# A change to a kernel

A Trainium2 kernel in raw Bass. Each change is traced through the code before it is run; then its result is given, and at the end why.

## The inputs

From the reference program:

~~~python
D_MODEL = 1024
BATCH = 1
SEQ = 512
DEPTH = 1
GRID_W = 64
CTX_LEN = 256
N_MOD = 6
DIFF_HEADS = 4
DIFF_DH = 64
DIFF_VD = 2 * DIFF_DH
ATTN_WIDTH = DIFF_HEADS * DIFF_VD
HY_WIDTH = D_MODEL - ATTN_WIDTH
HY_ORDER = 2
HY_DIRS = 2
HY_EMB_DIM = 33
HY_BANDS = (HY_EMB_DIM - 1) // 2
HY_FILTER_ORDER = 64
HY_DECAY_TARGET = 1e-2
HY_FAST_DECAY_PCT = 0.3
HY_SLOW_DECAY_PCT = 1.5
Q_COLS = DIFF_HEADS * 2 * DIFF_DH
K_COLS = Q_COLS
V_COLS = ATTN_WIDTH
HY_COLS = (HY_ORDER + 1) * HY_WIDTH
IN_COLS = Q_COLS + K_COLS + V_COLS + HY_COLS
MIX_WIDTH = ATTN_WIDTH + HY_WIDTH
D_FF = 2816
SHORT_CONV = 3
ROPE_BASE = 10000.0
QBLOCK = 128
EPS = 1e-6
F32 = jnp.float32
MEM_LEN = 256
MIX_WIDTH_2 = D_MODEL
HGRN_WIDTH = MIX_WIDTH_2 // 2
MLSTM_WIDTH = MIX_WIDTH_2 - HGRN_WIDTH
HGRN_HEADS = 4
HGRN_HEAD_DIM = HGRN_WIDTH // HGRN_HEADS
MLSTM_HEADS = 4
MLSTM_HEAD_DIM = MLSTM_WIDTH // MLSTM_HEADS
CONV_WIDTH = 5
XATTN_HEADS = 4
XATTN_HEAD_DIM = D_MODEL // XATTN_HEADS
CHUNK = 64
def setup_inputs(seed=0):
    out = dict(first_inputs(seed))
    for name, value in second_inputs(seed + 1).items():
        if name != "x":
            out[name + "_2"] = value
    return out
def setup_inputs(seed=0):
    import zlib
    import numpy as np
    out = dict(_drawn_inputs(seed))
    spreads = {}
    factors = {'norm_mix': 8.0,
     'norm_ffn': 8.0,
     'lam_q1': 8.0,
     'lam_k1': 8.0,
     'lam_q2': 3.715,
     'lam_k2': 24.747,
     'subln': 8.0,
     'hy_conv_b': 8.0,
     'hy_freq': 8.0,
     'hy_norm': 8.0,
     'ffn_conv_b': 8.0,
     'norm_xattn_2': 8.0,
     'norm_mem_2': 7.825,
     'hgrn_norm_2': 2.779,
     'mlstm_conv_b_2': 8.0,
     'mlstm_norm_2': 3.15,
     'norm_mlp_2': 6.518}
    for name, (base, spread) in spreads.items():
        noise = np.random.default_rng([zlib.crc32(name.encode()), seed]).standard_normal(out[name].shape)
        drawn = base * np.exp(spread * noise) if base else spread * noise
        out[name] = __import__('jax').numpy.asarray(drawn.astype(out[name].dtype))
    for name, factor in factors.items():
        out[name] = (out[name] * factor).astype(out[name].dtype)
    return out
~~~

## The kernel

This version passes the check below. Parts that the changes do not touch are left out, as marked.

~~~python
import math
from contextlib import ExitStack
import concourse.bass as bass
from concourse import mybir
import numpy as np
F32 = mybir.dt.float32
I32 = mybir.dt.int32
ALU = mybir.AluOpType
ACT = mybir.ActivationFunctionType
AX = mybir.AxisListType.X
P = 128
D = 1024
L = 512
CTX = 256
MEM = 256
KD = D // P
NT = L // P
HEADS = 4
# ... lines 19 to 22 left out
HC = HW // P
# ... lines 24 to 26 left out
D_FF2 = 4 * D
# ... lines 28 to 33 left out
XD = D // XH
# ... lines 35 to 61 left out
def job_plan():
# ... lines 63 to 108 left out
    for n, kind in enumerate(slabs2):
# ... lines 110 to 123 left out
    for h in range(HEADS):
        j += [f"br_{h}_{d}" for d in "fb"] + [f"g_{h}_{t}" for t in range(NT)]
        if h:
            j += [f"norm_mo_{h - 1}"]
# ... lines 128 to 135 stand in the diff
        if n < XH * NT:
            j += [f"xs_{n // NT}_{n % NT}"]
        if n >= 2:
            j += [f"xt_{(n - 2) // NT}_{(n - 2) % NT}"]
# ... lines 140 to 163 left out
def slab_plan():
# ... lines 165 to 174 left out
    s += [("out2", n, f"out2_{4 * n + 3}") for n in range(2)]
    s += [("xk", n, f"xkt_{n}_1") for n in range(2)] + [("xv", n, f"xv_{n}_1") for n in range(2)]
    s += [("xq", n, f"xq_{4 * n + 3}") for n in range(2)]
    s += [("xo", n, f"out3_{4 * n + 3}") for n in range(2)]
    for q in range(MQ):
        s += [(kind, n, f"{kind}_{4 * n + 3}") for kind in ("mup", "mdown") for n in (2 * q, 2 * q + 1)]
    return {(k, n): (i, last) for i, (k, n, last) in enumerate(s)}, [x for x in s]
SPLIT_KINDS = ("k", "v", "q", "out", "up", "down", "out2", "xk", "xv", "xq", "xo", "mup", "mdown")
FB_SPLIT = 1
IN2_SPLIT = 3
def split_plan(slab_list):
    return {k: i for i, k in enumerate([(k, n) for k, n, _ in slab_list
                                        if k in SPLIT_KINDS or (k == "in2" and n < IN2_SPLIT) or (k, n) == ("hy", 0)])}
def operand_plan():
    rest = [(n, k) for n in ("hx1", "hc", "mix", "ffn", "hx", "mix2", "mem", "xa", "ao", "mlp") for k in range(KD)]
    return {k: i for i, k in enumerate(rest)}
def norm_plan():
# ... lines 192 to 195 left out
    n += [(f"norm_ho_{h}", 1) for h in range(HEADS)] + [(f"norm_mo_{h}", 1) for h in range(HEADS)]
    n += [("norm_mem", KD), ("norm_xa", KD), ("norm_mlp", KD), ("norm_fin", KD)]
    out, at = {}, 0
    for name, k in n:
        out[name] = (at, k)
        at += k
    return out
def transform_tables():
    def turns(a, b, parts):
        return math.pi * (np.outer(a, b) % (2 * parts)) / parts
# ... lines 206 to 217 left out
def two_blocks(nc, io, out_dram):
    tables = {n: nc.inline_tensor(v, name="table_" + n).ap() for n, v in transform_tables().items()}
    jobs = job_plan()
    slabs, slab_list = slab_plan()
    norms = norm_plan()
    split_no = split_plan(slab_list)
    operand_no = operand_plan()
    NJ = len(jobs)
    with ExitStack() as ctx:
# ... lines 227 to 234 left out
        W = sb("weight_slots", [P, 2, 4096])
        W_lo = nc.alloc_sbuf_tensor_at("weight_slots_lo", [P, 2, 4096], R32, offset=nc.sbuf_base - 4 * 2 * 4096)
# ... lines 237 to 261 left out
        def parts(name, a, n):
            return nc.alloc_sbuf_tensor_at(name, [P, n, 512], R32, offset=arena_at + 4 * 512 * a)[:]
        def tile(a):
            return arena[:, a, :]
        def words(a, n):
            k = -(-n // 512)
            return arena[:, a:a + k, :].rearrange("p a b -> p (a b)")[:, 0:n]
# ... lines 269 to 276 left out
        Zdft = words(4, 2 * 1024).rearrange("p (t f) -> p t f", t=2)
        Bdft = words(8, 8 * 256).rearrange("p (f t) -> p f t", f=8)
        folded = words(12, 4 * 512).rearrange("p (c d t) -> p c d t", c=HC, d=2)
        ctxT = words(66, KD * CTX).rearrange("p (k t) -> p k t", k=KD)
# ... lines 281 to 289 left out
        w4 = words(46, 2048)
        kall = words(46, HEADS * KEYS).rearrange("p (m t) -> p m t", m=HEADS)
        qT = tiles(52, 4)
        hc = words(52, KD * CTX).rearrange("p (k t) -> p k t", k=KD)
        delta = words(56, 2048)
# ... lines 295 to 310 left out
        abuf = [words(8 + 3 * i, 2 * KEYS).rearrange("p (m t) -> p m t", m=2) for i in range(2)]
        obuf = tile(14)
        lam_in = words(80, 4 * DH).rearrange("p (a d) -> p a d", a=4)
        lam_prod = words(81, 2 * DH).rearrange("p (a d) -> p a d", a=2)
        x = tiles(70, 8)
        W_hi = parts("weights_hi", 0, 16).rearrange("p (s a) c -> p s (a c)", s=2)
        W_hi_in = {kind: parts("weights_hi_" + kind, a, 8).rearrange("p a c -> p (a c)")
                   for kind, a in (("k", 8), ("q", 62), ("v", 8), ("hy", 62))}
        hx1_lo, hx1_hi = parts("hx1_lo", 70, 8), parts("hx1_hi", 0, 8)
        hc_lo, hc_hi = (parts(n, a, 4).rearrange("p a c -> p (a c)").rearrange("p (k t) -> p k t", k=KD)
                        for n, a in (("hc_lo", 52), ("hc_hi", 78)))
        mix_lo, mix_hi = parts("mix_lo", 62, 8), parts("mix_hi", 46, 8)
        xn, xn_lo, xn_hi = tiles(48, 8), parts("xn_lo", 48, 8), parts("xn_hi", 58, 8)
        xq_in, xq_lo, xq_hi = tiles(58, 8), parts("xq_lo", 58, 8), parts("xq_hi", 48, 8)
        ff_lo, ff_hi = parts("ff_lo", 16, FFH[0]), parts("ff_hi", 32, FFH[0])
        ffa = [tile(28 + n) for n in range(4)]
        hx = tiles(0, 8)
        hx_hi = parts("hx_hi", 62, 8)
        hx_lo = []
        for a, k in ((40, 4), (78, 2), (82, 2)):
            p_ = parts(f"hx_lo_{a}", a, k)
            hx_lo += [p_[:, n, :] for n in range(k)]
        W_hi_in2 = [parts(f"weights_hi_in2_{a}", a, 8).rearrange("p a c -> p (a c)") for a in (46, 54)]
        q2, kf, kb, Fc, Gc = (words(a, 2048) for a in (8, 12, 16, 20, 24))
        lff, lfb = words(28, 2048), words(32, 2048)
        AB = [(words(28 + 4 * i, 1024), words(30 + 4 * i, 1024)) for i in range(2)]
        S = [words(36 + 5 * i, 2560) for i in range(2)]
        masks_f = words(54, len(LEVELS) * P).rearrange("p (n t) -> p n t", t=P)
        zbuf, ebuf = [tile(36), tile(37)], [tile(38), tile(39)]
        Vh = tiles(46, 4)
        mix2 = tiles(50, 8)
        mq, mk, Vm = tiles(58, 4), tiles(62, 4), tiles(66, 4)
        wgate = words(44, 1024).rearrange("p (k c) -> p k c", k=KD)
# ... lines 344 to 354 left out
        tri = words(40, 2 * P).rearrange("p (d t) -> p d t", d=2)
        mix2_lo, mix2_hi = parts("mix2_lo", 50, 8), parts("mix2_hi", 42, 8)
        memT, hm, kmem = (words(a, KD * MEM).rearrange("p (k t) -> p k t", k=KD) for a in (16, 20, 28))
        hm_lo, hm_hi = (parts(n, a, 4).rearrange("p a c -> p (a c)").rearrange("p (k t) -> p k t", k=KD)
                        for n, a in (("hm_lo", 20), ("hm_hi", 24)))
        vmem = words(32, 2 * D).rearrange("p (t e) -> p t e", t=2)
        qx = tiles(36, 8)
        xk_rows = words(36, 2 * D).rearrange("p (t e) -> p t e", t=2)
        pT = tiles(44, 2)
        pbuf = [tile(46), tile(47)]
        ao_lo, ao_hi = parts("ao_lo", 24, 8), parts("ao_hi", 16, 8)
        sq_lo, sq_hi = parts("sq_lo", 16, MH), parts("sq_hi", 32, MH)
        relu = [tile(a) for a in range(66, 70)]
        rsq = [tile(80), tile(81)]
        psum_full = sem("psum_full")
        psum_free = [sem(f"psum_free{b}") for b in range(8)]
        w_landed = [sem("w_landed0"), sem("w_landed1")]
# ... lines 372 to 376 left out
        def done(eng, name):
            eng.wait_ge(psum_full, jobs[name] + 1)
# ... lines 379 to 385 left out
            eng.wait_ge(sem("ld_" + name), 16)
        w_hi, w_lo = sem("w_hi"), sem("w_lo")
        x_hi, x_lo = sem("x_hi"), sem("x_lo")
        def slab_halves(kind, n):
            words_ = FFH[n // 4] * 256 if kind == "down" else 4096
            s = slabs[kind, n][0] % 2
            return [(s, 0, words_ // 2), (s, words_ // 2, words_)]
        def high(kind, n):
            if kind in W_hi_in:
                return W_hi_in[kind]
            return W_hi_in2[n % 2] if kind == "in2" else W_hi[:, slabs[kind, n][0] % 2, :]
        norm_acc = {"norm_x": 50, "norm_ctx": 51, "norm_hy": 60, "norm_ffn": 80, "norm_mid": 80, "norm_mix2": 81, "norm_mem": 83, "norm_xa": 83, "norm_mlp": 83, "norm_fin": 83}
        norm_names = list(norms)
        sq_list = []
        for name, (first, n) in norms.items():
# ... lines 401 to 416 left out
        def rows(w, c0, n):
            return w[:, c0:c0 + n].rearrange("(k p) c -> p k c", p=P)
        @block.sync
        def _(sp):
            def load(dst, src, name):
                sp.dma_start(dst, src).then_inc(sem("ld_" + name), 16)
# ... lines 423 to 427 left out
            def slot_free(s):
                if s >= 2:
                    done(sp, slab_list[s - 2][2])
            def k8(s):
                return W[:, s % 2, :].rearrange("p (k c) -> p k c", k=KD)
            def put(s, dst, src):
# ... lines 434 to 442 stand in the diff
            slab("mod", 1, io["w_mod"], 512)
            load(delta, io["delta"].partition_broadcast(P), "delta")
            slab("mod", 2, io["w_mod"], 1024)
            load(xin, io["xT"].rearrange("(k p) t -> p k t", p=P), "x")
            slab("mod", 3, io["w_mod"], 1536)
# ... lines 448 to 451 left out
            slab("k", 0, io["w_in"], 512)
            slab("q", 0, io["w_in"], 0)
            slab("v", 0, io["w_in"], 1024)
            for n in range(3):
                slab("hy", n, io["w_in"], 1536 + 512 * n)
            sp.wait_ge(sem("hx1_whole"), KD)
            load(Zdft, tables["dft_z"].rearrange("(t p) f -> p t f", p=P), "dft_z")
            for n in range(8, 12):
                slab("mod", n, io["w_mod"], 512 * n)
            done(sp, f"wt_{HEADS - 1}_{NT - 1}_1")
            load(Bdft, tables["idft_y"].rearrange("(f p) t -> p f t", p=P), "idft")
            for n in range(2):
                slab("out", n, io["w_out"], 512 * n)
            up_v = io["ffn_w_up"].rearrange("(k p) (a c) -> p k a c", p=P, a=2)
            def up_slab(s, n):
                k = k8(s).rearrange("p k (a c) -> p k a c", a=2)
                for a in range(2):
                    src = up_v[:, :, a, 256 * n:256 * n + 256] if isinstance(n, int) else up_v[:, :, a, bass.ds(256 * n, 256)]
                    sp.dma_start(k[:, :, a, :], src).then_inc(w_landed[s % 2], 16)
            down_v = [io["ffn_w_down"][0:P * FFH[0]].rearrange("(k p) c -> p k c", p=P),
                      io["ffn_w_down"][P * FFH[0]:].rearrange("(k p) c -> p k c", p=P)]
            def down_slab(n):
                s, kk = slabs["down", n][0], FFH[n // 4]
                slot_free(s)
                put(s, W[:, s % 2, 0:kk * 256].rearrange("p (k c) -> p k c", k=kk), down_v[n // 4][:, :, 256 * (n % 4):256 * (n % 4) + 256])
            for half in range(2):
                n0, count = FFH[0] // 2 * half, FFH[half] // 2
                s0, j0 = slabs["up", n0][0], jobs[f"up_{4 * n0}"]
                for n in range(2):
                    slot_free(s0 + n)
                    up_slab(s0 + n, n0 + n)
                with sp.Fori(0, count // 2 - 1) as i:
                    for n in range(2, 4):
                        sp.wait_ge(psum_full, j0 + 4 * (n - 1) + 8 * i)
                        up_slab(s0 + n, n0 + n + 2 * i)
                if count % 2:
                    slot_free(s0 + count - 1)
                    up_slab(s0 + count - 1, n0 + count - 1)
                for n in range(4):
                    down_slab(4 * half + n)
            for n in range(9):
                slab("in2", n, io["w_in_2"], 512 * n)
# ... lines 494 to 506 stand in the diff
            with sp.Fori(0, MQ) as q:
                for n in range(4):
                    sp.wait_ge(psum_full, j0 + 4 * (n - 1) + 16 * q)
# ... lines 510 to 512 left out
            for k in range(KD):
                sp.wait_ge(normed, first + k + 1)
                sp.dma_start(out_dram[P * k:P * k + P, :], hx[:, k, :]).then_inc(sem("stored"), 16)
            sp.wait_ge(sem("stored"), 16 * KD)
        @block.tensor
        def _(pe):
# ... lines 519 to 531 left out
            def landed(kind, n):
                s = slabs[kind, n][0]
                pe.wait_ge(w_landed[s % 2], 32 * (s // 2 + 1))
                return W[:, s % 2, :].rearrange("p (k c) -> p k c", k=KD)
            def norm_sum(name, width=L):
                first, n = norms[name]
                ps = begin(name)
                if name in norm_acc:
                    pe.wait_ge(sq_added, sq_count[sq_at[name, n - 2]])
                    mm(ps[:, 0:width], ones[:], tile(norm_acc[name])[:, 0:width], start=True, stop=False)
                    i = sq_at[name, n - 1]
                    pe.wait_ge(sq_ready, i + 1)
                    end(mm(ps[:, 0:width], ones[:], sq[i % 2][:, 0:width], start=False, stop=True))
                    return
                for k in range(n):
                    i = sq_at[name, k]
                    pe.wait_ge(sq_ready, i + 1)
                    ins = mm(ps[:, 0:width], ones[:], sq[i % 2][:, 0:width], start=k == 0, stop=k == n - 1)
                    if k < n - 1:
                        ins.then_inc(sq_used, 1)
                end(ins)
            def product(name, w, m, rhs, width=L, kk=KD):
                ps = begin(name)
                for k in range(kk):
                    ins = mm(ps[:, 0:width], w[:, k, P * m:P * m + P], rhs[:, k, 0:width], start=k == 0, stop=k == kk - 1)
                end(ins)
            def split_slab(kind, n):
                pe.wait_ge(w_lo, 2 * split_no[kind, n] + 2)
                s, _, end_ = slab_halves(kind, n)[1]
                k = end_ // 256 if kind == "down" else KD
                return [w[:, 0:end_].rearrange("p (k c) -> p k c", k=k) for w in (high(kind, n), W_lo[:, s, :])]
            def mm3(ps, lh, ll, rh, rl, start, stop):
                mm(ps, lh, rh, start=start, stop=False)
                mm(ps, lh, rl, start=False, stop=False)
                return mm(ps, ll, rh, start=False, stop=stop)
            seen_parts = [0]
            def operand(name, k):
                if name == "ao":
# ... lines 570 to 583 left out
            def together(banks, wh, wl, x2, ready_hi, ready_lo, done_one, middle=None, at=KD, width=L):
                for k in range(KD):
                    if k == at:
                        middle()
# ... lines 588 to 596 left out
            def first_products(kind, op, x2, width=L, middle=None, at=KD):
                w = split_slab(kind, 0)
                hi, lo = (lambda k, m, w_=w_: w_[:, k, P * m:P * m + P] for w_ in w)
                together([open_bank(f"{kind}_{m}") for m in range(4)], hi, lo, x2,
                         lambda k: pe.wait_ge(x_hi, operand_no[op, k] + 1), lambda k: operand(op, k), end, middle, at, width)
# ... lines 602 to 644 left out
            for n, (o, c, m) in enumerate(SPECTRA):
# ... lines 646 to 653 left out
                if n == 1:
                    modulation_columns(3)
                    norm_sum("norm_x")
            norm_sum("norm_ctx", CTX)
            first_products("k", "hx1", (hx1_hi, hx1_lo))
# ... lines 659 to 798 left out
            def up_jobs(half, u_, i, first=False):
                n0 = FFH[0] // 2 * half
                s, j0 = slabs["up", n0][0] + u_, jobs[f"up_{4 * n0}"]
                pe.wait_ge(w_lo, 2 * (split_no["up", n0] + u_ + 1) + 4 * i)
# ... lines 803 to 894 left out
            for n, kind in enumerate(["hi", "hg", "mq", "mk", "mv", "mo"]):
# ... lines 896 to 909 left out
                if n % 3 == 2:
# ... lines 911 to 923 left out
                    for e in range(2):
                        if last:
                            product(f"{kind}_{2 + e}", w, 2 + e, hx)
                        norm_sum(f"norm_ho_{2 * hp + e}")
# ... lines 928 to 936 left out
            for h in range(HEADS):
# ... lines 938 to 944 left out
                if h:
                    norm_sum(f"norm_mo_{h - 1}")
                for d, c in enumerate("fb"):
                    order = range(NT) if d == 0 else range(NT - 1, -1, -1)
                    for kind in ("num", "den"):
# ... lines 950 to 954 left out
                                evicted(pe, f"g_{h}_{j}")
                            lo, hi = (P * j, L) if d == 0 else (0, P * j + P)
                            lhs = Vm[:, j, P * h:P * h + P] if kind == "num" else ones[:]
                            ins = mm(ps[:, lo:hi], lhs, S2[d][:, j, lo:hi], start=n == 0, stop=n == NT - 1)
# ... lines 959 to 974 stand in the diff
                    token_product(f"xv_{n}_{t}", t, "mem", hm_hi, hm_lo, w)
                if n == 0:
                    for g in range(4):
                        ps = begin(f"xk_{g}")
                        for t in range(2):
                            evicted(pe, f"xkt_{g // 2}_{t}")
                        for i in range(4):
                            m, t = 2 * g + i // 2, i % 2
                            ins = nc.tensor.transpose(ps[:, P * i:P * i + P], xk_rows[:, t, P * m:P * m + P], ident)
                        end(ins)
            first_products("xq", "xa", (xq_hi, xq_lo))
            w_xq = split_slab("xq", 1)
# ... lines 987 to 998 left out
            def out3_high(tiles_):
                w = split_slab("xo", 0)
# ... lines 1001 to 1007 left out
            for n in range(XH * NT + 2):
# ... lines 1009 to 1011 left out
                if n < XH * NT:
# ... lines 1013 to 1017 left out
                    for k in range(2):
                        ins = mm(ps[:, 0:MEM], qx[:, 2 * h + k, P * t:P * t + P], kmem[:, 2 * h + k, :], start=k == 0, stop=k == 1)
# ... lines 1020 to 1026 left out
                if n >= 2:
                    if t == NT - 1:
                        for t in range(NT):
                            evicted(pe, f"xt_{h}_{t}")
                        for e in range(2):
                            ps = begin(f"xo_{h}_{e}")
                            for n_ in range(2):
                                c0 = XD * h + P * e
                                ins = mm(ps[:], vmem[:, n_, c0:c0 + P], pT[:, n_, :], start=n_ == 0, stop=n_ == 1)
                            end(ins)
            out3_high(range(2 * (XH - 1), KD))
            w = split_slab("xo", 0)
# ... lines 1039 to 1043 left out
            w = split_slab("xo", 1)
            for m in range(4):
                split_product(f"out3_{4 + m}", w, m, "ao", (ao_hi, ao_lo))
            norm_sum("norm_mlp")
            s0, j0, w0 = slabs["mup", 0][0], jobs["mup_0"], split_no["mup", 0]
            assert nxt[0] == j0 and MH + KD == 16
            with pe.Fori(0, MQ) as q:
                for n in range(4):
                    s = s0 + n
                    pe.wait_ge(w_lo, 2 * (w0 + n + 1) + 8 * q)
                    wh, wl = (w[:, s % 2, :].rearrange("p (k c) -> p k c", k=KD) for w in (W_hi, W_lo))
# ... lines 1055 to 1072 left out
            norm_sum("norm_fin")
            assert nxt[0] == NJ
        @block.scalar
        def _(act):
            A = nc.scalar.activation
            def copy(out, name, src):
                full(act, name)
                free(A(out, src, ACT.Copy), name)
            def log_exp_tables():
                act.preload_act_table_set("natural_log_exp_and_others")
# ... lines 1083 to 1088 stand in the diff
                f = ACT.Copy if bias is None else ACT.Identity
                A(dst, src, f, **({} if bias is None else {"bias": bias})).then_inc(x_hi, 1)
            def square_tile(name, k, src, width=L, scale=None):
                i = sq_at[name, k]
                if i >= 2:
                    pname, pk, pn = sq_list[i - 2]
                    if pk == pn - 1:
                        done(act, pname)
# ... lines 1097 to 1102 left out
            def norm_squares(name, src, width=L, before=None):
                at = norm_names.index(name)
                if at and name in norm_acc:
                    done(act, norm_names[at - 1])
# ... lines 1107 to 1110 left out
            def norm_factor(name, width=L, features=D):
                first = norms[name][0]
                ps = full(act, name)
                if first:
                    act.wait_ge(normed, first)
                free(A(rstd[:, 0:width], ps[:, 0:width], ACT.Ln, scale=1.0 / features, bias=eps[:]), name)
                evicted(act, name)
                A(rstd[:, 0:width], rstd[:, 0:width], ACT.Exp, scale=-0.5).then_inc(rstd_ready, 1)
            def norm_stat(name, src, width=L, features=D, before=None):
                norm_squares(name, src, width, before)
                norm_factor(name, width, features)
# ... lines 1122 to 1127 left out
            def mod_rows_out(s):
                if s in (2, 3, 8, 9):
                    done(act, f"modc_{s - 2}")
# ... lines 1131 to 1156 left out
            norm_factor("norm_x")
# ... lines 1158 to 1170 left out
            norm_factor("norm_ctx", CTX)
# ... lines 1172 to 1259 left out
            def gelu_tiles(half, i, u_, following):
# ... lines 1261 to 1263 left out
                if following is None:
                    s = slabs["up", n0][0] + u_ + 1
                    act.wait_ge(w_landed[s % 2], 32 * (s // 2 + 1) + 32 * i)
                    for a_, b_ in ((0, 2048), (2048, 4096)):
                        A(W_hi[:, s % 2, a_:b_], W[:, s % 2, a_:b_], ACT.Copy).then_inc(w_hi, 1)
# ... lines 1269 to 1313 left out
            A(r_mix, r_mix, ACT.Ln, scale=1.0 / D, bias=eps[:]).then_inc(sem("mix2_log"), 1)
# ... lines 1315 to 1382 left out
            for n, kind in enumerate(["hi", "hg", "mq", "mk", "mv", "mo"]):
# ... lines 1384 to 1393 left out
                if kind in ("mq", "mk"):
                    if kind == "mq":
                        for m in range(HC):
                            evicted(act, f"hg_{m}")
                            A(mix2[:, m, :], mix2[:, m, :], ACT.Silu).then_inc(sem("gate_ready"), 1)
# ... lines 1399 to 1401 left out
                if n % 3 == 2:
# ... lines 1403 to 1409 left out
                    if hp == 0:
                        for h in range(2):
                            norm_factor(f"norm_ho_{h}", features=P)
            done(act, "ho_3")
# ... lines 1414 to 1420 left out
            for e in range(2):
                projection_out(5, "mo", 2 + e)
                norm_factor(f"norm_ho_{2 + e}", features=P)
# ... lines 1424 to 1430 left out
            for k in range(HC):
                split_x(mix2_hi[:, k, :], mix2[:, k, :])
            def decay(h, d, c):
# ... lines 1434 to 1445 left out
                for n, j in enumerate(order):
                    b = slice(P * j, P * j + P)
                    c0 = 256 + 64 * j + row
                    A(m_diag[d][:, P * n:P * n + P], ps[:, b], ACT.Relu, scale=-1.0, bias=acol[:, c0:c0 + 1]).then_inc(sem("D_relu"), 1)
# ... lines 1450 to 1457 left out
            def head_factor(h):
                norm_squares(f"norm_mo_{h}", lambda k: m_h, before=lambda k: act.wait_ge(sem("mh_ready"), h + 1))
                norm_factor(f"norm_mo_{h}", features=P)
            for h in range(HEADS):
                for d, c in enumerate("fb"):
                    decay(h, d, c)
                if h == 0:
                    for m in range(HC):
                        evicted(act, f"mo_{m}")
                        A(mix2[:, 4 + m, :], mix2[:, 4 + m, :], ACT.Sigmoid).then_inc(sem("gate_ready"), 1)
# ... lines 1468 to 1475 left out
                if h:
                    act.wait_ge(normed, sum(norms[f"norm_mo_{h - 1}"]))
                    split_x(mix2_hi[:, HC + h - 1, :], mix2[:, HC + h - 1, :])
                if h == 1:
                    done(act, "mo_3")
                    split_w("out2", 0)
            head_factor(HEADS - 1)
            act.wait_ge(normed, sum(norms["norm_mo_3"]))
            split_x(mix2_hi[:, KD - 1, :], mix2[:, KD - 1, :])
            split_w("out2", 1)
            loaded(act, "mem")
            norm_stat("norm_mem", lambda k: memT[:, k, :], MEM)
            first, n = norms["norm_mem"]
            for k in range(n):
                act.wait_ge(normed, first + k + 1)
                split_x(hm_hi[:, k, :], hm[:, k, :])
            split_w("xk", 0)
# ... lines 1493 to 1501 stand in the diff
                for t in range(2):
                    copy(vmem[:, t, 512 * n:512 * n + 512], f"xv_{n}_{t}", PS[jobs[f"xv_{n}_{t}"] % 8][:])
                if n == 0:
# ... lines 1505 to 1511 left out
            split_w("xq", 1)
            for m in range(4):
                queries_out(m)
            def probs_out(h, t):
                if h:
                    done(act, f"xo_{h - 1}_1")
                copy(pT[:, :, P * t:P * t + P], f"xt_{h}_{t}",
                     PS[jobs[f"xt_{h}_{t}"] % 8][:, 0:MEM].rearrange("p (j t) -> p j t", j=2))
            for n in range(XH * NT + 3):
                if n < XH * NT:
                    name = f"xs_{n // NT}_{n % NT}"
                    act.wait_ge(sem("xmax"), n + 1)
                    if n >= 2:
                        done(act, f"xt_{(n - 2) // NT}_{(n - 2) % NT}")
                        act.wait_ge(sem("p_ready"), n - 1)
                    ps = full(act, name)
                    A(pbuf[n % 2][:, 0:MEM], ps[:, 0:MEM], ACT.Exp, bias=stat[:, n % 2, 1:2], scale=XD ** -0.5,
# ... lines 1529 to 1538 left out
                if n in (XO_SPLIT_0, XO_SPLIT_1):
                    split_w("xo", int(n == XO_SPLIT_1))
# ... lines 1541 to 1550 left out
            s0 = slabs["mup", 0][0]
            def mlp_part(q, last):
                for n in range(4):
                    if not (last and n == 3):
                        s = s0 + n + 1
                        act.wait_ge(w_landed[s % 2], 32 * (s // 2 + 1) + 64 * q)
                        for a, b in ((0, 2048), (2048, 4096)):
                            A(W_hi[:, s % 2, a:b], W[:, s % 2, a:b], ACT.Copy).then_inc(w_hi, 1)
# ... lines 1559 to 1575 left out
        def _(dve):
# ... lines 1577 to 1589 left out
                        before(k)
                    V.scalar_tensor_tensor(dst(k), src(k), gain(k), rstd[:, 0:width], ALU.mult, ALU.mult).then_inc(normed, 1)
            def split_w(kind, n, halves=(0, 1)):
                no = split_no[kind, n]
                for i in halves:
                    s, a, b = slab_halves(kind, n)[i]
                    dve.wait_ge(w_hi, 2 * no + i + 1)
                    V.tensor_tensor(W_lo[:, s, a:b], W[:, s, a:b], high(kind, n)[:, a:b].bitcast(F32), ALU.subtract).then_inc(w_lo, 1)
            def split_x(name, k, lo, value, hi, shift=None):
                dve.wait_ge(x_hi, operand_no[name, k] + 1)
                if shift is None:
                    ins = V.tensor_tensor(lo, value, hi.bitcast(F32), ALU.subtract)
                else:
                    ins = V.scalar_tensor_tensor(lo, value, shift, hi.bitcast(F32), ALU.add, ALU.subtract)
                return ins.then_inc(x_lo, 1)
# ... lines 1605 to 1612 left out
            def sine_argument(n):
# ... lines 1614 to 1618 left out
                link(V.tensor_scalar(sin_n[0:64, :], sin_n[0:64, :], MAGIC, None, ALU.subtract))
# ... lines 1620 to 1623 left out
            def spectrum_pair(o, c, m):
# ... lines 1625 to 1628 left out
                if c == "re":
                    V.tensor_tensor(k[:, 2 + m, :], k[:, m, :], ps[:], ALU.subtract)
                else:
                    V.tensor_tensor(k[:, 2 + m, :], ps[:], k[:, m, :], ALU.subtract)
# ... lines 1633 to 1638 left out
            def mod_products(s, rows_):
                acc = mod_acc[s % 2]
                for k in rows_:
# ... lines 1642 to 1645 left out
                    if k == 0:
                        done(dve, f"modc_{s - 2}")
# ... lines 1648 to 1657 left out
            for o in range(2):
                for t in range(NT):
# ... lines 1660 to 1672 left out
                    link(V.tensor_tensor(pd, pf, hb, ALU.subtract))
# ... lines 1674 to 1700 left out
            link(V.tensor_tensor(lam[:, 3:4], lam[:, 1:2], lam[:, 0:1], ALU.subtract))
# ... lines 1702 to 1785 left out
            def fold(o, c):
# ... lines 1787 to 1791 left out
                V.tensor_tensor(folded[:, c, 1, :], z[:, 0:256], z[:, 511:255:-1], ALU.subtract).then_inc(sem("fold_done"), 1)
# ... lines 1793 to 1795 left out
            for o in range(2):
                if o:
                    done(dve, "y_0_3")
                for m in range(HC):
# ... lines 1800 to 1809 left out
                    if m == HC - 1:
                        dve.wait_ge(sem("spec"), 2 * (HC * o + m + 1))
                        V.tensor_tensor(Y[:, m, :], Y[:, m, :], ta, ALU.subtract).then_inc(sem("y_last"), 1)
# ... lines 1813 to 1847 left out
            def gate_tiles(half, i, u_, following):
# ... lines 1849 to 1851 left out
                if following is None:
                    s, no = slabs["up", n0][0] + u_ + 1, split_no["up", n0] + u_ + 1
                    for e, (a_, b_) in enumerate(((0, 2048), (2048, 4096))):
                        dve.wait_ge(w_hi, 2 * no + e + 1 + 4 * i)
                        V.tensor_tensor(W_lo[:, s % 2, a_:b_], W[:, s % 2, a_:b_], W_hi[:, s % 2, a_:b_].bitcast(F32),
                                        ALU.subtract).then_inc(w_lo, 1)
# ... lines 1858 to 1873 left out
                for n in (2 * u_, 2 * u_ + 1):
# ... lines 1875 to 1878 left out
                    V.tensor_tensor(lo, f, hi.bitcast(F32), ALU.subtract).then_inc(sem("ff_lo"), 1)
# ... lines 1880 to 1921 left out
            for d, (lf, kk, C) in enumerate(((lff, kf, Fc), (lfb, kb, Gc))):
                for m in range(HC):
# ... lines 1924 to 1928 left out
                    V.tensor_tensor(kk[:, c], lf[:, c], zbuf[n % 2], ALU.subtract).then_inc(sem("kz_ready"), 1)
# ... lines 1930 to 1965 left out
            def exponents(hp, lev):
# ... lines 1967 to 1977 left out
                V.tensor_tensor(Ar, Gr, ref(Gc, 1, hp, lev, 1), ALU.subtract).then_inc(sem("EA_ready"), 1)
                V.tensor_tensor(Bl, ref(Gc, 1, hp, lev, 0), Gl, ALU.subtract)
                V.tensor_tensor(Br, Fr, ref(Fc, 0, hp, lev, 1), ALU.subtract).then_inc(sem("EB_ready"), 1)
# ... lines 1981 to 2010 left out
            def projection_out(kind, m):
# ... lines 2012 to 2015 left out
                if kind in ("mq", "mk"):
                    r_, o, c0 = (mk, mq, 0) if kind == "mq" else (Vm, mk, HC)
# ... lines 2018 to 2020 left out
                    w = [pc("mlstm_conv_w_2", 8 * i + c0 + m) for i in range(5)]
                    link(V.tensor_scalar(o[:, m, :], r_[:, m, :], w[2], pc("mlstm_conv_b_2", c0 + m), ALU.mult, ALU.add))
# ... lines 2023 to 2029 left out
            def head_out(h):
# ... lines 2031 to 2034 left out
                V.tensor_tensor(mix2[:, h, :], b, mix2[:, h, :], ALU.mult).then_inc(normed, 1)
# ... lines 2036 to 2057 left out
            link(V.scalar_tensor_tensor(m_lf[0:64, :], m_lf[0:64, :], 0.0, m_e[0:64, :], ALU.min, ALU.subtract))
# ... lines 2059 to 2067 left out
            V.tensor_tensor(m_a[0:64, :], m_ig[0:64, :], m_F[0:64, :], ALU.subtract).then_inc(sem("gate_a"), 1)
# ... lines 2069 to 2074 left out
            for k in range(HC):
                split_x("mix2", k, mix2_lo[:, k, :], mix2[:, k, :], mix2_hi[:, k, :])
            for t in range(NT):
                evicted(dve, f"mv_{t}")
            def head_scores(h, d, c):
                if h:
                    done(dve, f"den_{h - 1}_{c}")
# ... lines 2082 to 2107 left out
            def lstm_out(h):
                rstd_is(f"norm_mo_{h}")
                link(V.scalar_tensor_tensor(m_h, m_h, pc("mlstm_norm_2", h), rstd[:], ALU.mult, ALU.mult))
                dve.wait_ge(sem("gate_ready"), HC + h + 1)
                V.tensor_tensor(mix2[:, 4 + h, :], m_h, mix2[:, 4 + h, :], ALU.mult).then_inc(normed, 1)
                dve.wait_ge(normed, sum(norms[f"norm_mo_{h}"]))
            for h in range(HEADS):
# ... lines 2115 to 2122 left out
                if h:
                    k = HC + h - 1
                    split_x("mix2", k, mix2_lo[:, k, :], mix2[:, k, :], mix2_hi[:, k, :])
            lstm_out(HEADS - 1)
            split_x("mix2", KD - 1, mix2_lo[:, KD - 1, :], mix2[:, KD - 1, :], mix2_hi[:, KD - 1, :])
            def residual(kind, tiles_):
                for m in tiles_:
                    ps = full(dve, f"{kind}_{m}")
# ... lines 2131 to 2141 stand in the diff
            split_w("xv", 0)
            for m in range(KD):
                evicted(dve, f"out2_{m}")
            normalise("norm_xa", lambda k: x[:, k, :], lambda k: pc("norm_xattn_2", k), lambda k: xq_in[:, k, :])
            split_w("xv", 1)
            for k in range(4):
                split_x("xa", k, xq_lo[:, k, :], xq_in[:, k, :], xq_hi[:, k, :])
            split_w("xq", 0)
            for k in range(4, KD):
                split_x("xa", k, xq_lo[:, k, :], xq_in[:, k, :], xq_hi[:, k, :])
            split_w("xq", 1)
            def heads_low(h):
                for e in range(2):
# ... lines 2155 to 2157 left out
                    free(V.tensor_tensor(ao_lo[:, k, :], ps[:], ao_hi[:, k, :].bitcast(F32), ALU.subtract), f"xo_{h}_{e}")
            def memory_max(n):
# ... lines 2160 to 2163 left out
                link(V.reduce_max(st[:, 0:1], ps[:, 0:MEM], AX))
                V.tensor_scalar(st[:, 1:2], st[:, 0:1], -(XD ** -0.5), None, ALU.mult).then_inc(sem("xmax"), 1)
            memory_max(0)
            for n in range(XH * NT):
# ... lines 2168 to 2172 left out
                V.tensor_scalar(pbuf[n % 2][:, 0:MEM], pbuf[n % 2][:, 0:MEM], st[:, 3:4], None, ALU.mult).then_inc(sem("p_ready"), 1)
                if n >= NT and n % NT == 2:
                    heads_low(n // NT - 1)
                if n in (XO_SPLIT_0, XO_SPLIT_1):
                    split_w("xo", int(n == XO_SPLIT_1))
            heads_low(XH - 1)
            residual("out3", [0, 1, 2, 3, 4, 5])
            split_w("mup", 0)
            residual("out3", [6, 7])
# ... lines 2182 to 2186 left out
            s0, j0, w0 = slabs["mup", 0][0], jobs["mup_0"], split_no["mup", 0]
            def mlp_part(q, last):
                for n in range(4):
# ... lines 2190 to 2192 left out
                    if not (last and n == 3):
                        s = s0 + n + 1
                        for e, (a, b) in enumerate(((0, 2048), (2048, 4096))):
                            dve.wait_ge(w_hi, 2 * (w0 + n + 1) + e + 1 + 8 * q)
                            V.tensor_tensor(W_lo[:, s % 2, a:b], W[:, s % 2, a:b], W_hi[:, s % 2, a:b].bitcast(F32),
                                            ALU.subtract).then_inc(w_lo, 1)
                    if n < 2:
                        for m in range(4 * n, 4 * n + 4):
# ... lines 2201 to 2205 left out
                            V.tensor_tensor(sq_lo[:, m, :], rsq[m % 2], sq_hi[:, m, :].bitcast(F32), ALU.subtract).then_inc(sem("sq_lo"), 1)
# ... lines 2207 to 2220 left out
        def _(pool):
# ... lines 2222 to 2238 left out
            done(pool, "KOim_1_1")
# ... lines 2240 to 2245 left out
            done(pool, "hy_3")
            for k in range(KD):
                G.tensor_tensor(hx1[:, k, :], hx1_lo[:, k, :].bitcast(F32), hx1_hi[:, k, :].bitcast(F32), ALU.add).then_inc(sem("hx1_whole"), 1)
            def spectrum_sums(o):
                for m in range(HC - 1):
                    ta, tb = hyt[m % 2]
                    pool.wait_ge(sem("spec"), 2 * (HC * o + m + 1))
                    G.tensor_tensor(Y[:, m, :], Y[:, m, :], ta, ALU.subtract).then_inc(sem("y_added"), 1)
# ... lines 2254 to 2258 left out
            def split_half(kind, n, e):
                s, a, b = slab_halves(kind, n)[e]
                pool.wait_ge(w_hi, 2 * split_no[kind, n] + e + 1)
                G.tensor_tensor(W_lo[:, s, a:b], W[:, s, a:b], W_hi[:, s, a:b].bitcast(F32), ALU.subtract).then_inc(w_lo, 1)
# ... lines 2263 to 2393 left out
    io = {n: nc.dram_tensor("in_" + n, v.shape, mybir.dt.from_np(v.dtype), kind="ExternalInput").ap() for n, v in arrays.items()}
# ... lines 2395 to 2398 left out
~~~

## The check

Each version is built for the chip and then run in the instruction-level simulator with its race detector on. The run must end, and the outputs must be finite and agree with the reference within bounds. A version can fail by a data race, a semaphore race, a deadlock, NaN or inf, wrong values, a read of memory that it has not written, or a refusal by the build. The simulator fills memory that was never written with NaN and refuses most reads of bytes that still belong to an earlier tile.

## Change 1, to the kernel above

~~~diff
--- before.py
+++ after.py
@@ -128,8 +128,8 @@
         for d in "fb":
             j += [f"num_{h}_{d}", f"den_{h}_{d}", f"bg_{h}_{d}"]
     j += [f"norm_mo_{HEADS - 1}"]
-    j += [f"out2_{m}" for m in range(4)] + ["norm_mem"] + [f"out2_{m}" for m in range(4, KD)]
-    j += [f"xkt_{n}_{t}" for n in range(2) for t in range(2)] + ["norm_xa"] + [f"xv_0_{t}" for t in range(2)]
+    j += [f"out2_{m}" for m in range(5)] + ["norm_mem"] + [f"out2_{m}" for m in range(5, KD)]
+    j += [f"xkt_0_{t}" for t in range(2)] + ["norm_xa"] + [f"xkt_1_{t}" for t in range(2)] + [f"xv_0_{t}" for t in range(2)]
     j += [f"xk_{g}" for g in range(4)] + [f"xv_1_{t}" for t in range(2)]
     j += [f"xq_{m}" for m in range(4)]
     for n in range(XH * NT + 2):
@@ -434,9 +434,15 @@
                 h = dst.shape[1] // 2
                 for a, b in ((0, h), (h, dst.shape[1])):
                     sp.dma_start(dst[:, a:b], src[:, a:b]).then_inc(w_landed[s % 2], 16)
-            def slab(kind, n, w, c0):
+            def slot_split(s):
+                before_ = slab_list[s - 2]
+                sp.wait_ge(w_lo, 2 * split_no[before_[0], before_[1]] + 2)
+            def slab(kind, n, w, c0, early=False):
                 s = slabs[kind, n][0]
-                slot_free(s)
+                if early:
+                    slot_split(s)
+                else:
+                    slot_free(s)
                 put(s, k8(s), rows(w, c0, 512))
             slab("mod", 0, io["w_mod"], 0)
             load(w4[0:64, :], io["hy_w4"], "w4")
@@ -494,13 +500,13 @@
             for n in range(2):
                 slab("out2", n, io["w_out_2"], 512 * n)
             for n in range(2):
-                slab("xk", n, io["w_xkv_2"], 512 * n)
+                slab("xk", n, io["w_xkv_2"], 512 * n, early=True)
             for n in range(2):
-                slab("xv", n, io["w_xkv_2"], D + 512 * n)
+                slab("xv", n, io["w_xkv_2"], D + 512 * n, early=True)
             for n in range(2):
-                slab("xq", n, io["w_xq_2"], 512 * n)
+                slab("xq", n, io["w_xq_2"], 512 * n, early=True)
             for n in range(2):
-                slab("xo", n, io["w_xo_2"], 512 * n)
+                slab("xo", n, io["w_xo_2"], 512 * n, early=True)
             mu_v = io["w_up_2"].rearrange("(k p) c -> p k c", p=P)
             md_v = io["w_down_2"].rearrange("(k p) c -> p k c", p=P)
             s0, j0 = slabs["mup", 0][0], jobs["mup_0"]
@@ -959,16 +965,18 @@
                         end(ins)
                     ps = begin(f"bg_{h}_{c}")
                     end(mm(ps[:], sels[d], m_g[0:64, :], start=True, stop=True))
-            first_products("out2", "mix2", (mix2_hi, mix2_lo), middle=lambda: norm_sum(f"norm_mo_{HEADS - 1}"), at=KD - 1)
-            norm_sum("norm_mem", MEM)
+            first_products("out2", "mix2", (mix2_hi, mix2_lo), middle=lambda: norm_sum(f"norm_mo_{HEADS - 1}"), at=4)
             w = split_slab("out2", 1)
             for m in range(4):
                 split_product(f"out2_{4 + m}", w, m, "mix2", (mix2_hi, mix2_lo))
+                if m == 0:
+                    norm_sum("norm_mem", MEM)
             for n in range(2):
                 w = split_slab("xk", n)
                 for t in range(2):
                     token_product(f"xkt_{n}_{t}", t, "mem", hm_hi, hm_lo, w)
-            norm_sum("norm_xa")
+                if n == 0:
+                    norm_sum("norm_xa")
             for n in range(2):
                 w = split_slab("xv", n)
                 for t in range(2):
@@ -1083,6 +1091,8 @@
             def split_w(kind, n):
                 s = slabs[kind, n][0]
                 act.wait_ge(w_landed[s % 2], 32 * (s // 2 + 1))
+                if kind in ("xk", "xv", "xq", "xo"):
+                    done(act, slab_list[s - 2][2])
                 for s_, a, b in slab_halves(kind, n):
                     A(high(kind, n)[:, a:b], W[:, s_, a:b], ACT.Copy).then_inc(w_hi, 1)
             def split_x(dst, src, bias=None):
@@ -1493,9 +1503,10 @@
             norm_squares("norm_xa", lambda k: x[:, k, :], before=lambda k: evicted(act, f"out2_{k}"))
             for n in range(2):
                 split_w(*(("xk", 1) if n == 0 else ("xv", 0)))
+                if n:
+                    norm_factor("norm_xa")
                 for t in range(2):
                     copy(xk_rows[:, t, 512 * n:512 * n + 512], f"xkt_{n}_{t}", PS[jobs[f"xkt_{n}_{t}"] % 8][:])
-            norm_factor("norm_xa")
             first = norms["norm_xa"][0]
             for n in range(2):
                 split_w(*(("xv", 1) if n == 0 else ("xq", 0)))
@@ -2131,11 +2142,10 @@
                     free(V.tensor_tensor(x[:, m, :], ps[:], x[:, m, :], ALU.add), f"{kind}_{m}")
             residual("out2", [0])
             split_w("out2", 1)
-            residual("out2", [1, 2, 3])
+            residual("out2", [1, 2, 3, 4])
             normalise("norm_mem", lambda k: memT[:, k, :], lambda k: pc("norm_mem_2", k), lambda k: hm[:, k, :], MEM)
             for k in range(KD):
                 split_x("mem", k, hm_lo[:, k, :], hm[:, k, :], hm_hi[:, k, :])
-            residual("out2", [4])
             split_w("xk", 0)
             residual("out2", [5, 6, 7])
             split_w("xk", 1)
~~~

### Trace

1. Hunks in order.
 - Job list: `norm_mem` moves behind `out2_4`, and `norm_xa` behind `xkt_0_1`. Banks are job number mod 8.
 - SP: new `slot_split`, and `slab(..., early=False)`. An early slab waits on `w_lo` instead of `psum_full`.
 - SP: xk, xv, xq and xo (two slabs each) are loaded with `early=True` into `W` slots `s % 2`.
 - PE: `norm_mo_3` middle moves from k=7 to k=4. `norm_sum("norm_mem")` follows `out2_4`, and `norm_sum("norm_xa")` follows the xk slab 0 products.
 - ACT `split_w`: for the four early kinds, adds `done(act, slab_list[s - 2][2])`.
 - ACT: `norm_factor("norm_xa")` moves between `split_w("xv", 0)` and the `xkt_1` copies.
 - DVE: `residual("out2", [4])` joins the group before `normalise("norm_mem", ...)`.

2. Job order against PE order. With b the job number of `out2_0`, the list gives `out2_0..4` at b..b+4, `norm_mem` b+5, `out2_5..7` at b+6..b+8, `xkt_0` at b+9 and b+10, `norm_xa` b+11, `xkt_1` at b+12 and b+13. PE emits `first_products` (four jobs), m=0, `norm_mem`, m=1..3, `xkt_0_0`, `xkt_0_1`, `norm_xa`, `xkt_1`. The two sequences match, so `psum_full` counts still name the right jobs.

3. Does `norm_mo_3` at k=4 wait on anything that PE gives later? ACT runs `head_factor(HEADS - 1)` after its h loop, behind `sem("mh_ready")`, which concerns head 3. The printed lines show no `out2` result in that chain, and `out2_0` to `out2_3` end after it in either position. Operand k=7 needs `normed` of `norm_mo_3`, and the middle at k=4 precedes k=7. No cycle appears.

4. Moved norms, deadlock question. DVE now waits for `out2_4` before normalising mem. `out2_4` needs out2 slab 1 split: ACT does it before `norm_stat("norm_mem", ...)`, and DVE does it after `out2_0`, ahead of residual 4. PE then reaches `norm_mem`, whose squares ACT issues with no wait on DVE's residual 4 shown. For `norm_xa`, ACT issues its squares, then `split_w("xk", 1)`, the `xkt_0` copies, `split_w("xv", 0)` with `done` of `xkt_0_1`, then the factor. PE has `xkt_0_1` before `norm_xa`, and `xkt_1` after it, in step with ACT. Bank reuse: b+11 follows `out2_3`, b+12 follows `out2_4`, and b+13 follows `norm_mem`; each is evicted by an instruction earlier in its consumer's order. The chain runs forward.

5. The early load: which bytes does it overwrite, and who may still read them? `put(s, k8(s), ...)` writes `W[:, s % 2, :]`. For xk slab 0, `slab_list[s - 2]` is out2 slab 0, so SP waits only for `w_lo >= 2 * split_no["out2", 0] + 2`. That value is reached when GpSimd has made both halves of the low part. PE reads the high part through `high(...)` and the low part through `W_lo[:, s, :]`. The question is whether `W_lo` is separate from `W`.

6. The allocation lines are adjacent: `W = sb("weight_slots", [P, 2, 4096])`, then `W_lo = nc.alloc_sbuf_tensor_at("weight_slots_lo", [P, 2, 4096], R32, offset=nc.sbuf_base - 4 * 2 * 4096)`. `W` takes 4·2·4096 = 32768 bytes a partition, and the offset steps back exactly 32768 bytes from the base just after it. So `W_lo` lies on the bytes of `W`. The subtract `V.tensor_tensor(W_lo[:, s, a:b], W[:, s, a:b], high..., ALU.subtract)` uses the same s, a, b for output and input, so it works in place.

7. Could the base instead point to an independent region, the body of `sb` being left out? Arena tiles reach at least 83 (`norm_acc` uses 83), so the arena takes 84·2048 = 172032 bytes. With `W` that is 204800. A second separate 32768 would make 237568 bytes, beyond the 229376 active bytes (224 KiB) a partition that the Trainium skill's SBUF page gives. The passing version could not hold a separate `W_lo`; the alias stands.

8. Consequence for xk slab 0. The low part of out2 slab 0 is finished once GpSimd has subtracted, and ACT issues its half (`split_w("out2", 0)`) at h == 1 of the head loop. From then `w_lo` lets SP issue the DMA. PE reads `W_lo` of that slot only in `first_products("out2", ...)`, after all four heads, for `out2_0` to `out2_3`. Both the DMA and those matmuls wait for the same `w_lo` increment, and nothing orders one against the other. The removed wait, `slot_free(s)`, which is `done(sp, "out2_3")`, was exactly the ordering edge.

9. Does the new ACT wait close it? `done(act, slab_list[s - 2][2])` stands before ACT writes `W_hi` and so, through `w_hi`, before DVE writes the next `W_lo`. It guards those engine writes. It comes after `act.wait_ge(w_landed...)`, when the DMA has already written the slot. The DMA itself has no such wait, so the line leaves the gap open.

10. Same for the rest: xk 1 lands over the low part of out2 1 while `out2_4..7` read it, xv 0 over that of xk 0 during `xkt_0`, and likewise xq and xo. An SP DMA goes through its own queue, and the Trainium skill's overview states that the engines synchronize only through semaphores.

11. Could a semaphore race precede it? `w_landed[s % 2]` for xk 0 is incremented only after out2 0 has been split, and ACT's wait for out2 0 to land comes before that split. On the printed lines the earlier wait cannot be met by the later increments. The `slot_split` index is valid: each predecessor of an early slab (out2, xk, xv, xq) is in `SPLIT_KINDS`.

12. Forecast. The norm moves look sound; the first fault expected is the DMA of xk slab 0 into `W`, unordered with the matmul reads of `W_lo` on the same bytes. The wrong values that would follow rank behind it, because the race detector should meet the unordered pair itself. A data race is forecast.

Verdict before the run: it fails with a data race (chance of passing: 4 in 100).

### Result

The version failed with a data race.

~~~text
RaceCondition: Single-core race (core 0)
READ(weight_slots_lo_49) without proper synchronization with prior op WRITE(weight_slots) that updates w_landed0 to 752, but this READ only waited on w_landed0 >= 736. The prior op is SDMA packets on HWDGE queue of SP (qSPDynamicHW) engines 0,1,2,3,4,5,6,7,8,9,10,11,12,13,14,15 (#106 on engine 0).
Prior Instruction I-273 :  SP DMACopy wait:S[w_lo]>=58 out=[dt.float32@weight_slots_set:[[8192, 128], [512, 4], [1, 512]]] in=[dt.float32@in_w_xkv_2_set:[[2048, 128], [262144, 4], [1, 512]]] queue=qSPDynamicHW mode=Copy oob_is_err=True cce_op=AluOpType.bypass single_packet=False ant_dge_precooked=True  update:S[w_landed0]+=16
Current Instruction I-4757 :  PE Matmult out=[dt.float32@bank5_set:[[512, 128], [1, 512]]] in=[dt.float32r@mix2_hi_74_set:[[4096, 128], [1, 512]], dt.float32r@weight_slots_lo_49_set:[[8192, 128], [1, 128]]] start_tensor_calc=False stop_tensor_calc=False tile_size=(128, 128) tile_position=(0, 0) 
~~~

## Why change 1 failed

Another version passed the same check. Against the failing version (the hunks that bear on the fault; 3 others are left out):

~~~diff
--- before.py
+++ after.py
@@ -180,6 +180,7 @@
         s += [(kind, n, f"{kind}_{4 * n + 3}") for kind in ("mup", "mdown") for n in (2 * q, 2 * q + 1)]
     return {(k, n): (i, last) for i, (k, n, last) in enumerate(s)}, [x for x in s]
 SPLIT_KINDS = ("k", "v", "q", "out", "up", "down", "out2", "xk", "xv", "xq", "xo", "mup", "mdown")
+LOW_TILES = {("out2", 1): 58, ("xk", 0): 32, ("xk", 1): 58, ("xv", 0): 40}
 FB_SPLIT = 1
 IN2_SPLIT = 3
 def split_plan(slab_list):
@@ -390,6 +391,9 @@
             words_ = FFH[n // 4] * 256 if kind == "down" else 4096
             s = slabs[kind, n][0] % 2
             return [(s, 0, words_ // 2), (s, words_ // 2, words_)]
+        low_parts = {key: parts(f"weights_lo_{key[0]}_{key[1]}", a, 8).rearrange("p a c -> p (a c)") for key, a in LOW_TILES.items()}
+        def low(kind, n):
+            return low_parts[kind, n] if (kind, n) in LOW_TILES else W_lo[:, slabs[kind, n][0] % 2, :]
         def high(kind, n):
             if kind in W_hi_in:
                 return W_hi_in[kind]
@@ -434,13 +438,10 @@
                 h = dst.shape[1] // 2
                 for a, b in ((0, h), (h, dst.shape[1])):
                     sp.dma_start(dst[:, a:b], src[:, a:b]).then_inc(w_landed[s % 2], 16)
-            def slot_split(s):
-                before_ = slab_list[s - 2]
-                sp.wait_ge(w_lo, 2 * split_no[before_[0], before_[1]] + 2)
-            def slab(kind, n, w, c0, early=False):
+            def slab(kind, n, w, c0):
                 s = slabs[kind, n][0]
-                if early:
-                    slot_split(s)
+                if slab_list[s - 2][:2] in LOW_TILES:
+                    sp.wait_ge(w_lo, 2 * split_no[slab_list[s - 2][:2]] + 2)
                 else:
                     slot_free(s)
                 put(s, k8(s), rows(w, c0, 512))
@@ -500,13 +501,13 @@
             for n in range(2):
                 slab("out2", n, io["w_out_2"], 512 * n)
             for n in range(2):
-                slab("xk", n, io["w_xkv_2"], 512 * n, early=True)
+                slab("xk", n, io["w_xkv_2"], 512 * n)
             for n in range(2):
-                slab("xv", n, io["w_xkv_2"], D + 512 * n, early=True)
+                slab("xv", n, io["w_xkv_2"], D + 512 * n)
             for n in range(2):
-                slab("xq", n, io["w_xq_2"], 512 * n, early=True)
+                slab("xq", n, io["w_xq_2"], 512 * n)
             for n in range(2):
-                slab("xo", n, io["w_xo_2"], 512 * n, early=True)
+                slab("xo", n, io["w_xo_2"], 512 * n)
             mu_v = io["w_up_2"].rearrange("(k p) c -> p k c", p=P)
             md_v = io["w_down_2"].rearrange("(k p) c -> p k c", p=P)
             s0, j0 = slabs["mup", 0][0], jobs["mup_0"]
@@ -565,7 +566,7 @@
                 pe.wait_ge(w_lo, 2 * split_no[kind, n] + 2)
                 s, _, end_ = slab_halves(kind, n)[1]
                 k = end_ // 256 if kind == "down" else KD
-                return [w[:, 0:end_].rearrange("p (k c) -> p k c", k=k) for w in (high(kind, n), W_lo[:, s, :])]
+                return [w[:, 0:end_].rearrange("p (k c) -> p k c", k=k) for w in (high(kind, n), low(kind, n))]
             def mm3(ps, lh, ll, rh, rl, start, stop):
                 mm(ps, lh, rh, start=start, stop=False)
                 mm(ps, lh, rl, start=False, stop=False)
@@ -1605,7 +1606,7 @@
                 for i in halves:
                     s, a, b = slab_halves(kind, n)[i]
                     dve.wait_ge(w_hi, 2 * no + i + 1)
-                    V.tensor_tensor(W_lo[:, s, a:b], W[:, s, a:b], high(kind, n)[:, a:b].bitcast(F32), ALU.subtract).then_inc(w_lo, 1)
+                    V.tensor_tensor(low(kind, n)[:, a:b], W[:, s, a:b], high(kind, n)[:, a:b].bitcast(F32), ALU.subtract).then_inc(w_lo, 1)
             def split_x(name, k, lo, value, hi, shift=None):
                 dve.wait_ge(x_hi, operand_no[name, k] + 1)
                 if shift is None:
~~~

`W_lo` is allocated at `offset=nc.sbuf_base - 4 * 2 * 4096`, which is 32768 bytes back, directly after the equally large `W`. The two share bytes, and the split subtracts in place.

`slot_split` lets SP overwrite a slot once `w_lo` reaches `2 * split_no + 2`. The message's `w_lo>=58` gives split number 28. Counting the split slabs, 3 (k, q, v) + 1 (hy 0) + 2 (out) + 11 (up) + 8 (down) + 3 (in2) = 28, so that is out2 0. I-273 is therefore the load of xk 0. PE waits for the same 58 in `split_slab`, then I-4757 reads `weight_slots_lo` against `mix2_hi`. Nothing orders the load after that read. It waited for `w_landed0` 736, while the DMA's first half raises it to 752.

In the passing kernel `slot_free`, i.e. `done(sp, "out2_3")`, gave the order. The repair restores it for xk 0, because `("out2", 0)` is not in `LOW_TILES`. For the four listed slabs `low()` puts the low parts outside `W`, so the early load only follows their split. This is a cure.

A chip could be harmed: the Trainium skill's overview calls unsynchronised access to the same memory a real hazard, and wherever the load lands before the read, raw xk weights would stand in for out2's low parts (not run).

The trace in hindsight. Steps 6 to 8 decided it: the 32768-byte step back, the space sum 172032 + 32768 + 32768 = 237568 against 229376, and the one `w_lo` count that releases both DMA and matmul. The message confirms the alias, naming a WRITE to `weight_slots` against a READ of `weight_slots_lo_49`, and 58 fixes the pair as xk 0 over out2 0. Step 9's point, that ACT's `done` comes after the landing, holds. The further pairs of step 10 were not reported (not run); in the passing version they are removed by `low()` or by the return to `slot_free`. Steps 3 and 4 rested partly on left-out lines; the printed hunks of the passing version do not touch that norm order, but three hunks are left out.

To carry over. When a buffer's reload is released by an earlier event than its last reader, check every allocation placed at an explicit offset over it: an in-place split leaves its result in the bytes that the load overwrites.
